# A change to a kernel

A Trainium2 kernel in raw Bass. Each change is traced through the code before it is run; then its result is given, and at the end why.

## The inputs

From the reference program:

~~~python
D_MODEL = 2048
BATCH = 1
SEQ = 128
DEPTH = 2
DEC_BATCH = 1
DEC_SEQ = 256
PAST_LEN = 128
GRID_W = 64
HEAD_DIM = 64
ATTN_W = D_MODEL // 2
N_HEADS = ATTN_W // HEAD_DIM
N_KV_HEADS = 4
GQA_GROUP = N_HEADS // N_KV_HEADS
KV_W = N_KV_HEADS * HEAD_DIM
POOL_W = D_MODEL // 4
POOL_WINDOWS = (2, 4, 8, 16)
POOL_GROUPS = len(POOL_WINDOWS)
POOL_GW = POOL_W // POOL_GROUPS
CONV_W = D_MODEL // 4
CONV_K = 31
MIX_W = ATTN_W + POOL_W + CONV_W
IN_W = ATTN_W + 2 * KV_W + POOL_W + 2 * CONV_W
WINDOW = 128
BLOCK = 128
D_FF = 4 * D_MODEL
ROPE_BASE = 10000.0
EPS = 1e-6
NEG = -1e30
kernel_name = 'hybrid_pool_swa_conformer_flow_step'
_drawn_inputs = setup_inputs
def setup_inputs(seed: int = 0) -> dict:
    key = jax.random.key(seed)
    ks = jax.random.split(key, 24)
    def nrm(k, shape, scale):
        return jax.random.normal(k, shape, jnp.float32) * scale
    return {
        'x_prompt': nrm(ks[0], (BATCH, SEQ, D_MODEL), 1.0),
        'x_sample': nrm(ks[1], (DEC_BATCH, DEC_SEQ, D_MODEL), 1.0),
        'cache_k': nrm(ks[2], (DEC_BATCH, DEPTH, PAST_LEN, N_KV_HEADS, HEAD_DIM), 1.0),
        'cache_v': nrm(ks[3], (DEC_BATCH, DEPTH, PAST_LEN, N_KV_HEADS, HEAD_DIM), 1.0),
        'c': nrm(ks[4], (DEC_BATCH, D_MODEL), 1.0),
        'c_ctx': nrm(ks[5], (D_MODEL,), 1.0),
        'w_ada': nrm(ks[6], (DEPTH, D_MODEL, 6 * D_MODEL), D_MODEL ** -0.5),
        'b_ada': nrm(ks[7], (DEPTH, 6 * D_MODEL), 0.02),
        'g_pre1': 1.0 + nrm(ks[8], (DEPTH, D_MODEL), 0.02),
        'g_post1': 1.0 + nrm(ks[9], (DEPTH, D_MODEL), 0.02),
        'g_pre2': 1.0 + nrm(ks[10], (DEPTH, D_MODEL), 0.02),
        'g_post2': 1.0 + nrm(ks[11], (DEPTH, D_MODEL), 0.02),
        'w_in': nrm(ks[12], (DEPTH, D_MODEL, IN_W), D_MODEL ** -0.5),
        'sink': nrm(ks[13], (DEPTH, N_HEADS), 0.5),
        'w_pool': nrm(ks[14], (DEPTH, POOL_GROUPS, POOL_GW, POOL_GW), POOL_GW ** -0.5),
        'pool_scale': 1.0 + nrm(ks[15], (DEPTH, POOL_W), 0.1),
        'conv_dw': nrm(ks[16], (DEPTH, CONV_K, CONV_W), CONV_K ** -0.5),
        'conv_b': nrm(ks[17], (DEPTH, CONV_W), 0.02),
        'conv_ln_g': 1.0 + nrm(ks[18], (DEPTH, CONV_W), 0.02),
        'conv_ln_b': nrm(ks[19], (DEPTH, CONV_W), 0.02),
        'w_conv_pw': nrm(ks[20], (DEPTH, CONV_W, CONV_W), CONV_W ** -0.5),
        'w_out': nrm(ks[21], (DEPTH, MIX_W, D_MODEL), MIX_W ** -0.5),
        'w_mlp1': nrm(ks[22], (DEPTH, D_MODEL, D_FF), D_MODEL ** -0.5),
        'w_mlp2': nrm(ks[23], (DEPTH, D_FF, D_MODEL), D_FF ** -0.5),
    }
def setup_inputs(seed=0):
    import zlib
    import numpy as np
    out = dict(_drawn_inputs(seed))
    spreads = {}
    factors = {'g_pre1': 2.946,
     'g_post1': 4.326,
     'g_pre2': 4.622,
     'g_post2': 4.843,
     'sink': 64.0,
     'conv_b': 7.116,
     'conv_ln_g': 8.0,
     'conv_ln_b': 8.0,
     'cache_k': 8.0,
     'cache_v': 8.0}
    for name, (base, spread) in spreads.items():
        noise = np.random.default_rng([zlib.crc32(name.encode()), seed]).standard_normal(out[name].shape)
        drawn = base * np.exp(spread * noise) if base else spread * noise
        out[name] = __import__('jax').numpy.asarray(drawn.astype(out[name].dtype))
    for name, factor in factors.items():
        out[name] = (out[name] * factor).astype(out[name].dtype)
    return out
~~~

## The kernel

This version passes the check below. Parts that the changes do not touch are left out, as marked.

~~~python
from contextlib import ExitStack
import concourse.bass as bass
from concourse import mybir
F32 = mybir.dt.float32
F32R = mybir.dt.float32r
ALU = mybir.AluOpType
ACT = mybir.ActivationFunctionType
AX_X = mybir.AxisListType.X
P = 128
D = 2048
DEPTH = 2
CTX, LAT = 128, 256
TOK = CTX + LAT
GROUPS = ((0, 0, CTX), (1, CTX, TOK))
DT = D // P
# ... lines 16 to 18 left out
TAPS = 31
CONV_UNITS = 26
# ... lines 21 to 26 left out
CHUNK = 8
CHUNKS = D_FF // P // CHUNK
NC = 512
TT = TOK // P
Q_IN, Q_OUT, Q_MLP = 0, 12, 20
Q_CHUNK = 8
Q_LAYER = Q_MLP + CHUNKS * Q_CHUNK
B_IN, B_MLP = 0, 12
# ... lines 35 to 49 left out
WIDE_BLOCKS = ({0: ((0, 20, 1), (1, 0, 2), (1, 1, 2)), 4: ((1, 8, 3), (1, 9, 3), (1, 10, 3))},
               {0: ((1, 20, 1),), 4: ()})
def half_of_quad(layer, lo, blocks=3):
    return {k: 2 * s + h for s in range(min(blocks, len(WIDE_BLOCKS[layer][lo]))) for h, k in enumerate(WIDE_QUADS[s])}
def blocks_of_chunk(layer, lo, blocks=3):
    return min(blocks, len(WIDE_BLOCKS[layer][lo]))
def turn_quad(layer, lo, blocks=3):
    n = blocks_of_chunk(layer, lo, blocks)
    return WIDE_TURNS[n - 1] if n else None
def turns_before(layer, lo, i):
    return i + (TURNS + layer * (LATE_TURNS + 1) + lo)
def wide_before(layer, lo, i, slot):
    return i * len(WIDE_BLOCKS[layer][lo]) + (ADA_WIDE * layer + 3 * lo * (1 - layer) + slot)
# ... lines 63 to 69 left out
BANK_ACC, BANK_ADA = 4, 7
# ... lines 71 to 78 left out
LAT_BANKS = ((0, 1), (2, 7), (4, 5), (6, 3))
# ... lines 80 to 84 left out
STEPS = [(pair, what) for pair in range(HEADS // 2) for what in range(3)]
LAST = len(STEPS)
AHEAD = 4
ADA_STEPS = 3 * (ADA_BLOCKS - ADA_MIX) // 2
ROW_CHUNKS = (256, 384, 512, 896)
def taps_at(u):
    done = [min(4 * TAPS, -(-4 * TAPS * max(v, 0) // CONV_UNITS)) for v in (u, u + 1)]
# ... lines 92 to 98 left out
        self.engine, self.sem, self.n = engine, sem, 0
# ... lines 100 to 107 left out
def backbone(nc, x_prompt, x_sample, cache_k, cache_v, c, c_ctx, w_ada, b_ada, g_pre1, g_post1, g_pre2,
# ... lines 109 to 111 left out
    with ctx:
# ... lines 113 to 130 left out
        h_hi = new("h_hi", [DT, TOK], F32R)
        h_lo = new("h_lo", [DT, TOK], F32R)
# ... lines 133 to 137 left out
        full = new("full", [DT, TOK])
        hid_hi = at("hid_hi", [CHUNK, TOK], F32R, t_at)
        hid_lo = at("hid_lo", [CHUNK, TOK], F32R, t_at + 4 * CHUNK * TOK)
# ... lines 141 to 179 left out
        rot = at("rot", [4, LAT], F32, t_off(prob_n))
        ck = at("ck", [256], F32, t_off(prob_n + 4 * LAT))
        k_out = at("k_out", [256], F32, t_off(prob_n + 4 * LAT + 256))
        cos_t = at("cos_t", [LAT], F32, t_off(2 * prob_n))
        sin_t = at("sin_t", [LAT], F32, t_off(2 * prob_n + LAT))
# ... lines 185 to 188 left out
        rot2 = at("rot2", [4, LAT], F32, t_off(o_pw))
# ... lines 190 to 220 left out
        ps = ctx.enter_context(nc.psum_tensor("ps", [P, 8, 512], F32))
        gate_rows = nc.dram_tensor("gate_rows", [2 * DEPTH, 2, D], F32).ap()
        def sems(names):
            return [sem(n) for n in names.split()]
        raw_landed = [sem(f"raw_landed{s}") for s in range(SLOTS)]
        ada_landed = [sem(f"ada_landed{s}") for s in range(SLOTS)]
        aside_landed = [sem(f"aside_landed{s}") for s in range(SLOTS)]
        hi_ready, lo_ready, unit_used, acc_free = sems("hi_ready lo_ready unit_used acc_free")
        acc_done, acc_added, side_done, side_free = sems("acc_done acc_added side_done side_free")
        f_done, f_added, f_squared, gates_turned, gates_copied, rows_stored, gates_landed, gate_done, coefs_ready = sems(
            "f_done f_added f_squared gates_turned gates_copied rows_stored gates_landed gate_done coefs_ready")
# ... lines 232 to 237 stand in the diff
        rows_landed, sinks_landed, consts_ready = sems("rows_landed sinks_landed consts_ready")
        prompt_landed, sample_landed = sems("prompt_landed sample_landed")
        rows_turned, cond_raw, cond_sig, cond_ready, x_turned, x_copied = sems(
            "rows_turned cond_raw cond_sig cond_ready x_turned x_copied")
        x_updated, full_ready, h_hi_ready, h_ready = sems("x_updated full_ready h_hi_ready h_ready")
        conv_w_landed, pads_ready, sig_ready, conv_ready, ln_sum, cen_ready, csq_ready, csq_used = sems(
            "conv_w_landed pads_ready sig_ready conv_ready ln_sum cen_ready csq_ready csq_used")
        glu_ready, edge_landed = sems("glu_ready edge_landed")
        masks_ready = sem("masks_ready")
        lnv_ready, lnstd_ready, ln_ready, silu_sig, conv_act, pw_ready, pw_hi, pw_done = sems(
            "lnv_ready lnstd_ready ln_ready silu_sig conv_act pw_ready pw_hi pw_done")
        pool_summed, pooled, pool_mm, pool_hi, pool_done = sems("pool_summed pooled pool_mm pool_hi pool_done")
        rope_landed, cachev_landed, kv_turned, v_ready, ck_turned, ck_taken, kd_ready, kv_out = sems(
            "rope_landed cachev_landed kv_turned v_ready ck_turned ck_taken kd_ready kv_out")
        s_ready, nb_ready, s_read, p_ready, rden_ready, pn_ready, t_ready, pt_ready, o_ready, o_taken, o_hi, o_done = sems(
            "s_ready nb_ready s_read p_ready rden_ready pn_ready t_ready pt_ready o_ready o_taken o_hi o_done")
        relu_ready, sqh_ready, hidh_ready, hid_ready, facc_zero = sems("relu_ready sqh_ready hidh_ready hid_ready facc_zero")
        y_stored, c_landed, c_turned = sems("y_stored c_landed c_turned")
        dve_chain, pool_chain = sems("dve_chain pool_chain")
        def quad(layer, phase):
            return layer * Q_LAYER + phase
        def blk(layer, phase):
            return layer * B_LAYER + phase
        def per_token(t, n, lo=0, hi=TOK):
            return t[:, lo:hi].unsqueeze(1).to_broadcast([P, n, hi - lo])
        def wide(w, j):
            return w[:, j % 4, :, :].rearrange("p a b -> p (a b)").rearrange("p (k n) -> p k n", k=2)
        def tokens(t):
            return slice(P * t, P * t + P)
        def ctx_turned(p, g):
            return 8 * (p - 1) + g + 1
# ... lines 269 to 277 stand in the diff
            def load_unit(j, q, src, skew=0):
                sp.wait_ge(lo_ready, 4 * q + (j - 3 + skew))
                sp.dma_start(raw[:, j % 4, :, :], src).then_inc(raw_landed[j % 4], 16)
            def load_wide(j, q, w, layer, row, col, wait=True):
                if wait:
# ... lines 283 to 290 left out
            def load_ada_late(b, j):
                sp.wait_ge(ada_used, wide_before(0, 4, 3, 2) * 8 + (4 * (ADA_BLOCKS + b) + j - 3))
                src = w_ada[1, 1024 * b + 2 * P * j:1024 * b + 2 * P * j + 2 * P, LATE_BLOCK * NC:LATE_BLOCK * NC + NC]
                sp.dma_start(wide(ada_raw, j), src.rearrange("(k p) n -> p k n", p=P)).then_inc(ada_landed[j], 16)
            def load_ada_wide(layer, lo, i, b, j):
                sp.wait_ge(ada_used, wide_before(layer, lo, i, 0) * 8 + (4 * (ADA_BLOCKS + b) + j - 3))
                of, begin, step = WIDE_BLOCKS[layer][lo][b // 2]
                src = w_ada[of, 1024 * (b % 2) + 2 * P * j:1024 * (b % 2) + 2 * P * j + 2 * P, bass.ds(i * (step * NC) + begin * NC, NC)]
# ... lines 299 to 301 left out
            def load_blocks(layer, w, q, col, ada, first_ada=False):
                for j in range(8):
                    load_unit(j, q, part(w, layer, 512 * (j % 4), col + UC * (j // 4)))
                    if ada is not None and j >= 4:
                        load_ada(0, ada, 0, j % 4)
                    elif ada is not None and not first_ada:
                        load_ada(0, ada - 2, 1, j)
# ... lines 309 to 399 left out
        def _(pool):
# ... lines 401 to 410 left out
            def ctx_lows(p):
                for g in range(4):
                    kts = slice(4 * g, 4 * g + 4)
# ... lines 414 to 417 left out
                    nc.gpsimd.tensor_tensor(h_lo[:, kts, tokens(0)], full[:, kts, tokens(0)], h_hi[:, kts, tokens(0)].bitcast(F32),
                                            ALU.subtract).then_inc(ctx_lo, 1)
            for layer in range(DEPTH):
                if layer == 0:
                    pool.wait_ge(h_ready, 8)
                else:
                    ctx_lows(2 * layer)
                    pool.wait_ge(ctx_lo, 4 * 2 * layer)
                    pool.wait_ge(norm_lo, 4 * 2 * layer)
# ... lines 427 to 443 left out
                pool.wait_ge(acc_free, blk(layer, 6))
# ... lines 445 to 470 left out
                done = layer * LAST
                def normalise(s):
                    n, k = (TOK if STEPS[s][1] else CTX), s % 2
                    pool.wait_ge(rden_ready, done + s + 1)
                    nc.gpsimd.tensor_tensor(prob[:, k, :, 0:n], prob[:, k, :, 0:n], rden[:, k, :].unsqueeze(2).to_broadcast([P, 2, n]),
                                            ALU.mult).then_inc(pn_ready, 1)
                def out_low(s):
                    pair, what = STEPS[s]
                    pool.wait_ge(o_hi, done + s + 1)
                    nc.gpsimd.tensor_tensor(h_lo[:, pair, tokens(what)], o_sb[:, s % 2, :], h_hi[:, pair, tokens(what)].bitcast(F32),
                                            ALU.subtract).then_inc(o_done, 1)
# ... lines 482 to 487 left out
                pool.wait_ge(ctx_lo, 4 * (2 * layer + 1))
                pool.wait_ge(norm_lo, 4 * (2 * layer + 1))
# ... lines 490 to 493 left out
        def _(act):
            def w_high(j, q, to=None):
                act.wait_ge(raw_landed[j % 4], 16 * (q + (j // 4 + 1)))
                dst = w_hi if to is None else to
                nc.scalar.activation(dst[:, j % 4, :, :], raw[:, j % 4, :, :], ACT.Copy).then_inc(hi_ready, 1)
# ... lines 499 to 527 left out
            def copy_out(pair, tile):
                nc.scalar.activation(z[:, bass.ds(tile, 2), :], ps[:, 2 * pair:2 * pair + 2, 0:TOK], ACT.Copy).then_inc(acc_free, 1)
            def two_out(tile):
                return {3: lambda: copy_out(0, tile), 7: lambda: copy_out(1, tile + 2)}
            def h_high(i):
                act.wait_ge(full_ready, i + 1)
                nc.scalar.activation(h_hi[:, 2 * i:2 * i + 2, :], full[:, 2 * i:2 * i + 2, :], ACT.Copy).then_inc(h_hi_ready, 1)
# ... lines 535 to 553 left out
            def modulate(kt, a, b, src, layer, k, shift):
                return nc.scalar.activation(full[:, kt, a:b], src, ACT.Identity, scale=coef[:, k, kt, a // P > 0:(a // P > 0) + 1],
                                            bias=mods[:, layer, shift + kt, a // P > 0:(a // P > 0) + 1])
            def modulate_ctx(p, g, *how):
                act.wait_ge(xt_ready, ctx_turned(p, g))
                for i in range(4):
                    last = modulate(4 * g + i, 0, CTX, ps[:, CTX_BANKS[g], P * i:P * i + P], *how)
                last.then_inc(full_act, 1)
            def modulate_lat(p, g, *how):
                act.wait_ge(xt_ready, lat_turned(p, g))
# ... lines 564 to 569 stand in the diff
            def high_lat(p, g):
                act.wait_ge(full_act, lat_full(p, g))
                act.wait_ge(full_dve, lat_full(p, g))
                nc.scalar.activation(h_hi[:, 4 * g:4 * g + 4, CTX:TOK], full[:, 4 * g:4 * g + 4, CTX:TOK], ACT.Copy).then_inc(norm_hi, 1)
            def close_stage(r, q, layer, k, shift):
                p, how = r + 1, (layer, k, shift)
# ... lines 576 to 582 left out
                square_x(r, 1)
                square_f(r, 3, 2)
                root_x(p, 1)
                root_f(r, 2)
                act.wait_ge(coefs_ready, 2 * r + 2)
                modulate_ctx(p, 0, *how)
# ... lines 589 to 597 stand in the diff
                act.wait_ge(unit_used, 4 * q + 4)
                w_high(3, q + 1)
                high_ctx(p, 2)
                modulate_lat(p, 2, *how)
                high_lat(p, 2)
                high_ctx(p, 3)
                modulate_lat(p, 3, *how)
                high_lat(p, 3)
# ... lines 606 to 623 left out
            for g in range(12):
                b, j = divmod(g, 4)
                act.wait_ge(x_turned, g + 1)
                nc.scalar.activation(full[:, 4 * j:4 * j + 4, P * b:P * b + P],
                                     ps[:, X_BANKS[g % 2], :].rearrange("p (t n) -> p t n", n=P), ACT.Copy).then_inc(x_copied, 1)
# ... lines 629 to 633 left out
            for layer in range(DEPTH):
# ... lines 635 to 642 left out
                else:
                    with act.Fori(0, 2) as i:
                        eight_units(quad(layer, Q_IN) + i * 2, two_out(i * 4 + CA0))
                act.wait_ge(acc_free, blk(layer, 4))
                nc.scalar.activation(z[:, CG0:CG0 + 4, :], z[:, CG0:CG0 + 4, :], ACT.Sigmoid).then_inc(sig_ready, 1)
                for k, tile in enumerate((PU0, K0, Q0)):
                    eight_units(quad(layer, Q_IN + 4) + k * 2, two_out(tile))
# ... lines 650 to 671 left out
                nc.scalar.activation(vt[:, 2, :], ps[:, 5, 0:256], ACT.Copy).then_inc(v_ready, 1)
                nc.scalar.activation(k_out[:, :], ps[:, 5, 256:512], ACT.Copy).then_inc(v_ready, 1)
                store_gates(2 * layer)
                for t in range(4):
                    act.wait_ge(pw_ready, 4 * layer + t + 1)
                    nc.scalar.activation(h_hi[:, 12 + t, :], ps[:, t, 0:TOK], ACT.Copy).then_inc(pw_hi, 1)
                done = layer * LAST
                def exps(s):
                    pair, what = STEPS[s]
                    n, k = (TOK if what else CTX), s % 2
                    act.wait_ge(nb_ready, done + s + 1)
                    if done + s >= 2:
                        act.wait_ge(t_ready, done + s - 1)
# ... lines 685 to 689 left out
                def out_high(s):
                    pair, what = STEPS[s]
                    act.wait_ge(o_taken, done + s + 1)
                    nc.scalar.activation(h_hi[:, pair, tokens(what)], o_sb[:, s % 2, :], ACT.Copy).then_inc(o_hi, 1)
                def side_copy(n, t):
                    if t < 2:
                        act.wait_ge(side_done, 8 * layer + 2 * n + t + 1)
                    else:
                        act.wait_ge(unit_used, 4 * (quad(layer, Q_OUT) + n) + 4)
# ... lines 699 to 701 left out
                    nc.scalar.activation(dst, ps[:, BANK_ACC + t, :], ACT.Copy).then_inc(side_free, 1)
# ... lines 703 to 724 left out
                def relu_out(pair, tile, ch, b):
                    hidden = ch * 4 + b
                    nc.scalar.activation(z[:, 16:18, :], ps[:, 2 * pair:2 * pair + 2, 0:TOK], ACT.Relu).then_inc(acc_free, 1)
                    act.wait_ge(acc_free, blk(layer, B_MLP + 1) + ch * B_CHUNK + b)
                    act.wait_ge(hid_ready, hidden + (32 * layer + 1))
                    nc.scalar.activation(z[:, 18:20, :], z[:, 16:18, :], ACT.Square).then_inc(sqh_ready, 1)
                    act.wait_ge(sqh_ready, hidden + (32 * layer + 1))
                    nc.scalar.activation(hid_hi[:, bass.ds(tile, 2), :], z[:, 18:20, :], ACT.Copy).then_inc(hidh_ready, 1)
# ... lines 733 to 746 left out
                act.wait_ge(hid_ready, 32 * (layer + 1) + 1)
# ... lines 748 to 755 left out
        def _(dve):
            chain = Chain(dve, dve_chain)
            nc.vector.memset(rden[:, 0, 1:2], 0.0).then_inc(hid_ready, 1)
            for i in range(TT):
                nc.vector.memset(row_sum[:, i // 2, i % 2:i % 2 + 1], 0.0).then_inc(acc_added, 1)
            def w_low(j, q, spare=False, skew=0):
                high, low = (e_hi, e_lo) if spare else (w_hi, w_lo)
                dve.wait_ge(hi_ready, 4 * q + (j + 1 + skew))
                nc.vector.tensor_tensor(low[:, j % 4, :, :], raw[:, j % 4, :, :], high[:, j % 4, :, :].bitcast(F32),
                                        ALU.subtract).then_inc(lo_ready, 1)
# ... lines 766 to 781 left out
            def products(block, b, j, mark0, turned, turns, slot):
                n, k0 = block * 2 + (ADA_BLOCKS + b), mark0 + 3 * (4 * b + j)
                begin = b % 2 == 0 and j == 0
# ... lines 785 to 816 left out
            def chunk_mods(layer, lo, i, n):
                for slot in range(n):
                    of, begin, step = WIDE_BLOCKS[layer][lo][slot]
                    block_mods(turns_before(layer, lo, i), n, slot, of, i * (4 * step) + 4 * begin)
            def eight_units(q, before=None, after=None, prefetch=8):
                for j in range(8):
# ... lines 823 to 826 left out
                    for f in (after or {}).get(j, ()):
# ... lines 828 to 866 left out
            def modulate(kt, a, b, src, layer, k, shift):
                return nc.vector.tensor_scalar(full[:, kt, a:b], src, coef[:, k, kt, a // P > 0:(a // P > 0) + 1],
                                               mods[:, layer, shift + kt, a // P > 0:(a // P > 0) + 1], ALU.mult, ALU.add)
            def modulate_ctx(p, g, *how):
                dve.wait_ge(xt_ready, ctx_turned(p, g))
                for i in range(4):
                    last = modulate(4 * g + i, 0, CTX, ps[:, CTX_BANKS[g], P * i:P * i + P], *how)
                last.then_inc(full_dve, 1)
            def modulate_lat(p, g, *how):
                dve.wait_ge(xt_ready, lat_turned(p, g))
# ... lines 877 to 882 stand in the diff
                nc.vector.tensor_tensor(h_lo[:, kts, CTX:TOK], full[:, kts, CTX:TOK], h_hi[:, kts, CTX:TOK].bitcast(F32),
                                        ALU.subtract).then_inc(norm_lo, 1)
            def last_quad(r, n):
                return quad(r // 2, Q_OUT + 4 if r % 2 == 0 else Q_MLP + (CHUNKS - 1) * Q_CHUNK + 4) + n
            def close_stage(r, before, layer, k, shift, q):
                p, how = r + 1, (layer, k, shift)
# ... lines 889 to 895 left out
                    sum_squares_x(r, t - 1)
                    sum_squares_f(r, t)
                    norm_x(p, t - 1)
                    update_x(r, t)
                dve.wait_ge(coefs_ready, 2 * r + 2)
# ... lines 901 to 909 stand in the diff
                for g in (2, 3):
                    modulate_lat(p, g, *how)
                    low_lat(p, g)
            def turned_gates(r, bank, col):
                dve.wait_ge(gates_turned, r + 1)
# ... lines 915 to 948 left out
            def rows_mods(n):
                tile = DT * (n % 2) + 4 * (n // 2)
                dve.wait_ge(ada_turned, 2 * n + 2)
                for b in range(2):
                    kts = slice(tile + 2 * b, tile + 2 * b + 2)
                    nc.vector.tensor_tensor(mods[:, 0, kts, :],
                                            ps[:, ADA_FIRST[n % 2], 4 * b:4 * b + 4].rearrange("p (t g) -> p t g", g=2),
                                            pb[:, 0, kts].unsqueeze(2).to_broadcast([P, 2, 2]), ALU.add).then_inc(mods_ready, 1)
            def first_rows(c):
                quad_kts = slice(4 * c, 4 * c + 4)
# ... lines 959 to 971 left out
                for i in (2 * c, 2 * c + 1):
                    kts = slice(2 * i, 2 * i + 2)
# ... lines 974 to 976 left out
                    nc.vector.tensor_tensor(h_lo[:, kts, :], full[:, kts, :], h_hi[:, kts, :].bitcast(F32),
                                            ALU.subtract).then_inc(h_ready, 1)
# ... lines 979 to 983 left out
            for layer in range(DEPTH):
# ... lines 985 to 1016 left out
                for i in range(3):
                    after = {j: [lambda c=c: tap(c) for c in taps_at(8 * i + j)] for j in range(8)}
# ... lines 1019 to 1028 left out
                def center():
                    dve.wait_ge(ln_sum, layer + 1)
                    chain.link(nc.vector.tensor_scalar(rstd[:, :], ps[:, BANK_SUM, 0:TOK], 1.0 / 512, None, ALU.mult))
                    nc.vector.tensor_tensor(act_in[:, :, :], conv[:, :, :], per_token(rstd, 4), ALU.subtract).then_inc(cen_ready, 1)
# ... lines 1033 to 1053 left out
                def pool_low():
                    for g in range(4):
                        dve.wait_ge(pool_hi, 4 * layer + g + 1)
                        nc.vector.scalar_tensor_tensor(out=h_lo[:, 8 + g, :], in0=ps[:, g, 0:TOK],
                                                       scalar=pa[:, layer, POOL_S + g:POOL_S + g + 1],
                                                       in1=h_hi[:, 8 + g, :].bitcast(F32), op0=ALU.mult, op1=ALU.subtract).then_inc(pool_done, 1)
# ... lines 1060 to 1082 left out
                after = {j: [lambda c=c: tap(c) for c in taps_at(24 + j)] for j in range(8)}
# ... lines 1084 to 1091 left out
                for t in range(4):
                    dve.wait_ge(pw_hi, 4 * layer + t + 1)
                    nc.vector.tensor_tensor(h_lo[:, 12 + t, :], ps[:, t, 0:TOK], h_hi[:, 12 + t, :].bitcast(F32), ALU.subtract).then_inc(pw_done, 1)
                dve.wait_ge(masks_ready, 2 * (layer + 1))
                done = layer * LAST
                def stats(s):
                    pair, what = STEPS[s]
                    k = s % 2
                    dve.wait_ge(s_ready, done + s + 1)
# ... lines 1101 to 1107 left out
                    nc.vector.tensor_tensor(sink_in[:, k, :], nbias[:, k, :], nsinks[:, layer, 2 * pair:2 * pair + 2], ALU.subtract).then_inc(nb_ready, 1)
                def denominator(s):
                    k = s % 2
                    dve.wait_ge(p_ready, done + s + 1)
                    chain.link(nc.vector.tensor_tensor(row_sum[:, k, :], row_sum[:, k, :], sink_e[:, k, :], ALU.add))
                    nc.vector.reciprocal(rden[:, k, :], row_sum[:, k, :]).then_inc(rden_ready, 1)
                def turned_out(s):
                    pair, what = STEPS[s]
                    dve.wait_ge(t_ready, done + s + 1)
# ... lines 1117 to 1121 left out
                def take_out(s):
                    dve.wait_ge(o_ready, done + s + 1)
                    if done + s >= 2:
                        dve.wait_ge(o_done, done + s - 1)
# ... lines 1126 to 1171 left out
                def hidden_low(tile, n):
                    dve.wait_ge(hidh_ready, n + 1)
                    nc.vector.tensor_tensor(hid_lo[:, bass.ds(tile, 2), :], z[:, 18:20, :], hid_hi[:, bass.ds(tile, 2), :].bitcast(F32),
                                            ALU.subtract).then_inc(hid_ready, 1)
                def ada_products(lo, i, b, j, mark0):
                    products(wide_before(layer, lo, i, 0), b, j, mark0, flipped, turns_before(layer, lo, i), b // 2)
                def add_acc(ch, n, t):
# ... lines 1179 to 1181 left out
                    if t < 2:
                        dve.wait_ge(acc_done, ch * 8 + (56 * layer + 2 * n + t + 1))
                    else:
                        dve.wait_ge(unit_used, ch * (4 * Q_CHUNK) + 4 * quad(layer, Q_MLP + 4 + n) + 4)
                    dve.wait_ge(acc_added, i + 3)
                    dst = facc[:, place(n), t, :]
                    nc.vector.tensor_tensor(dst, dst, ps[:, BANK_ACC + t, :], ALU.add).then_inc(acc_added, 1)
                last_layer = layer == DEPTH - 1
                def mlp_quad(lo, i, k, mark0, adds=None, blocks=3):
                    ch, halves = i + lo, half_of_quad(layer, lo, blocks)
                    with_products = k + 1 in halves
                    late = with_products and k >= 4
                    for j in range(4):
                        if k == 3 and j == 3:
                            hidden_low(2 * k, ch * 4 + (k + 32 * layer))
                        tail = blocks < 3 and k == 6 and not last_layer
                        if tail and j == 3:
                            early_units(ch * Q_CHUNK + quad(layer, Q_MLP + k + 2))
# ... lines 1200 to 1203 left out
                        w_low(j, ch * Q_CHUNK + quad(layer, Q_MLP + k + 1), blocks < 3 and k == 6 and j < 3,
                              TAIL_SKEW if tail and j == 3 else 0)
                        if k < 3 and j == 3:
                            hidden_low(2 * k, ch * 4 + (k + 32 * layer))
                        if with_products and not (late and j == 2):
                            ada_products(lo, i, halves[k + 1], j, mark0)
                        if k == turn_quad(layer, lo, blocks) and j == 3:
                            chunk_mods(layer, lo, i, blocks_of_chunk(layer, lo, blocks))
                r, ch = 2 * layer + 1, CHUNKS - 1
                for lo, hi in PARTS:
                    n0, marks_each = chain.n, 12 * len(half_of_quad(layer, lo))
                    with dve.Fori(0, hi - lo) as i:
                        for k in range(Q_CHUNK):
# ... lines 1217 to 1220 left out
                    chain.n = n0 + (hi - lo) * marks_each
# ... lines 1222 to 1228 left out
                for k in range(4):
                    mlp_quad(lo, ch - lo, k, n1, None, 2)
                    if k == 0:
                        turned_gates(r, BANK_ADA, 0)
                dve.wait_ge(acc_added, 84 * (layer + 1) + 3)
                for n in range(3):
# ... lines 1235 to 1237 left out
                    mlp_quad(lo, ch - lo, 4 + n, n1, add_n, 2)
# ... lines 1239 to 1241 left out
                if not last_layer:
                    close_stage(r, other_chunks, layer + 1, 0, SH1, quad(layer + 1, 0))
                else:
                    for t in range(TT):
                        add_f(r, 3, t, other_chunks)
                        gate_f(r, 3, t)
                        sum_squares_f(r, t)
                        update_x(r, t)
# ... lines 1250 to 1258 stand in the diff
                                                    start=begin and k == 0 and i == 0, stop=end and k == 3 and i == 2)
                last.then_inc(unit_used, 1)
            def unit_tok(j, q, kt, hi, lo, t, begin, end, bank=BANK_ACC, spare=False):
                high, low = (e_hi, e_lo) if spare else (w_hi, w_lo)
                for k in range(2):
                    for i, (v, w) in enumerate(((hi, high), (lo, high), (hi, low))):
                        last = nc.tensor.matmul(ps[:, bank + t, :], v[:, kt + k, tokens(t)], wide(w, j)[:, k, :],
                                                start=begin and k == 0 and i == 0, stop=end and k == 1 and i == 2)
                return last
            def unit_all(j, q, kt, hi, lo, free, done, bank=BANK_ACC):
                pe.wait_ge(lo_ready, 4 * q + (j + 1))
                for t in range(TT):
                    if j == 0:
                        free(t)
                    last = unit_tok(j, q, kt, hi, lo, t, j == 0, j == 3, bank)
                    if done and j == 3 and t < 2:
                        last.then_inc(done, 1)
                last.then_inc(unit_used, 1)
# ... lines 1277 to 1280 left out
            def close_stage(r, q, kt0, hi, lo, free, beside=None, before=None, begun=0):
                for n in range(3):
                    for j in range(0 if n else begun, 4):
                        if before:
                            before(n, j)
                        unit_all(j, q + n, kt0 + 2 * j, hi, lo, (lambda t, n=n: free(n, t)), f_done, F_BANKS[n])
                        if beside:
                            beside(n, j)
                for t in range(TT):
                    free(3, t)
                    for j in range(4):
                        if t == 0:
                            pe.wait_ge(lo_ready, 4 * (q + 3) + (j + 1) + (TAIL_SKEW if j == 3 and r < 2 * DEPTH - 1 else 0))
                        last = unit_tok(j, q + 3, kt0 + 2 * j, hi, lo, t, j == 0, j == 3, F_BANKS[3], j < 3)
# ... lines 1295 to 1297 left out
                        last.then_inc(f_done, 1)
            def keep_warm(n, bank):
                for i in range(n):
                    nc.tensor.matmul(ps[:, bank, P:2 * P], ident[:, :], cond_all[:, 0:P], start=True, stop=True)
            def turn_block(t, kt, bank, col):
# ... lines 1303 to 1309 stand in the diff
                for g in range(4):
                    for i in range(4):
                        last = turn_block(0, 4 * g + i, CTX_BANKS[g], P * i)
                    last.then_inc(xt_ready, 1)
                pe.wait_ge(mods_ready, (TURNS, TURNS + ADA_WIDE - 1, TURNS + ADA_WIDE)[p - 1])
                pe.wait_ge(gates_copied, p)
                pe.wait_ge(xn_ready, 3 * (p - 1) + 2)
                turn_lat(1, 0)
                turn_lat(1, 1)
                keep_warm(FILL, LAT_BANKS[0][0])
# ... lines 1320 to 1331 stand in the diff
                batch = 0 if w < BATCHES[1][0] else 1
                first, n = BATCHES[batch]
                begin, end = w == first and v == 0, w == first + n - 1 and v == 3
                for u in (2 * v, 2 * v + 1):
                    pe.wait_ge(ada_landed[u % 4], 16 * (2 * w + u // 4 + 1 - ADA_ASIDE))
                if begin:
# ... lines 1338 to 1341 left out
                for u in (2 * v, 2 * v + 1):
                    for k in range(2):
                        g = 2 * (u % 2) + k
                        last = nc.tensor.matmul(ps[32 * g:32 * g + 32, BANK_ADA, :], cond_at(2 * u + k, w - first),
                                                wide(ada_raw, u)[:, k, :], start=begin, stop=end)
# ... lines 1347 to 1373 left out
            def turn_sums(blocks, n):
                pe.wait_ge(sums_folded, blocks + n)
                pe.wait_ge(mods_ready, blocks + TURNS)
                moving = cond[:, :, 2:2 + 2 * n].rearrange("p (t r) m -> p r t m", r=4)
                for r in range(4):
# ... lines 1379 to 1391 stand in the diff
                        after[j]()
            pe.wait_ge(consts_ready, 3)
            pe.wait_ge(c_landed, 32)
            nc.tensor.transpose(ps[:, BANK_SUM, 0:2 * DT], c_rows[0:2 * DT, :], ident[0:2 * DT, 0:2 * DT]).then_inc(c_turned, 1)
            pe.wait_ge(cond_ready, 1)
# ... lines 1397 to 1402 left out
            def turn_first_x(g):
                b, j = divmod(g, 4)
# ... lines 1405 to 1410 left out
            def unit_rows(u, part):
# ... lines 1412 to 1414 left out
                for k, t in ((part // 2, 2 * (part % 2)), (part // 2, 2 * (part % 2) + 1)):
                    for i, (w, v) in enumerate(((w_hi, h_hi), (w_hi, h_lo), (w_lo, h_hi))):
# ... lines 1417 to 1437 left out
            for u in range(PAIRS - 2, PAIRS):
                for part in range(4):
                    unit_rows(u, part)
            for layer in range(DEPTH):
                first = layer == 0
# ... lines 1443 to 1450 stand in the diff
                else:
                    two_blocks(quad(layer, Q_IN + 4), blk(layer, B_IN + 4), after={1: lambda: turn_sums(wide_before(0, 4, 3, 2), 1)})
                    with pe.Fori(1, 3) as i:
                        two_blocks(quad(layer, Q_IN + 4) + i * 2, blk(layer, B_IN + 4) + i * 2)
                def ln_sums():
# ... lines 1456 to 1468 left out
                two_blocks(quad(layer, Q_IN + 10), blk(layer, B_IN + 10), ADA_QKV // 2 + 3 if first else None,
                           after={2: turn_then_sums, 4: ln_squares})
# ... lines 1471 to 1479 left out
                for g in range(4):
                    pe.wait_ge(acc_free, blk(layer, B_MLP) - (1 if g < 2 else 0))
# ... lines 1482 to 1494 left out
                done = layer * LAST
                def scores(s):
                    pair, what = STEPS[s]
                    a, b = (TOK - LAT, 512) if what else (0, CTX)
                    if s:
                        pe.wait_ge(s_read, done + s)
                    for e in range(2):
                        half = slice(64 * e, 64 * e + 64)
                        last = nc.tensor.matmul(ps[:, e, 0:b - a], z[half, pair, P * what:P * what + P],
                                                kd[half, pair // 2, a:b], start=True, stop=True)
                    last.then_inc(s_ready, 1)
                def turn(s):
                    pair, what = STEPS[s]
                    pe.wait_ge(pn_ready, done + s + 1)
                    if done + s >= 1:
                        pe.wait_ge(pt_ready, done + s)
                    if done + s >= 2:
                        pe.wait_ge(o_taken, done + s - 1)
# ... lines 1513 to 1517 left out
                def mix(s):
                    pair, what = STEPS[s]
                    kv = pair // 2
                    blocks = (1, 2, 3) if what else (0,)
                    pe.wait_ge(pt_ready, done + min(s + 2, LAST))
                    if done + s >= 1:
                        pe.wait_ge(o_taken, done + s)
# ... lines 1525 to 1529 left out
                def side_piece(c):
# ... lines 1531 to 1536 left out
                    last = unit_tok(j, q, 8 + 2 * j, h_hi, h_lo, t, j == 0, j == 3)
# ... lines 1538 to 1541 left out
                def out_piece(c):
                    j, t = divmod(c - 48, TT)
                    q = quad(layer, Q_OUT + 4)
                    if t == 0:
                        pe.wait_ge(lo_ready, 4 * q + (j + 1))
                        pe.wait_ge(o_done, done + 6 * (j + 1))
                    if j == 0:
                        pe.wait_ge(side_free, 12 * layer + 9 + t + 1)
                    last = unit_tok(j, q, 2 * j, h_hi, h_lo, t, j == 0, False)
# ... lines 1551 to 1554 left out
                def step(i):
# ... lines 1556 to 1558 left out
                    ada = first and i < ADA_STEPS
                    if i < LAST:
                        scores(i)
                        any_piece(2 * i + AHEAD)
                        if ada:
# ... lines 1564 to 1568 left out
                    if i < LAST + 2:
# ... lines 1570 to 1572 left out
                        if ada and what == 0:
# ... lines 1574 to 1586 left out
                    step(i)
                def out_before(n, j):
                    if n == 0:
                        pe.wait_ge(o_done, done + LAST)
                def out_taken(n, t):
                    if n > 1:
# ... lines 1593 to 1623 stand in the diff
                    if k == 0:
                        pe.wait_ge(mods_ready, TURNS + (wide_before(0, 4, 3, 0) if layer == 0 else ADA_WIDE + 4))
                        turn_gates(r, 3, BANK_ADA, 0)
                    if k == 1:
                        pe.wait_ge(gates_copied, r + 1)
                def last_hidden(n, j):
                    if n == 0:
                        pe.wait_ge(hid_ready, 32 * (layer + 1) - 3 + j + 1)
                def last_taken(n, t):
                    if n == 0:
                        pe.wait_ge(acc_added, 84 * (layer + 1) + t + 1)
                    elif n > 1:
                        pe.wait_ge(f_added, 12 * r + 3 * (n - 2) + t + 1)
                def last_beside(n, j):
                    if 4 + n == turn_quad(layer, lo, 2) and j == 2:
                        turn_sums(wide_before(layer, lo, ch - lo, 0), blocks_of_chunk(layer, lo, 2))
                close_stage(r, quad(layer, Q_MLP) + ch * Q_CHUNK + 4, 0, hid_hi, hid_lo, last_taken, last_beside, last_hidden)
# ... lines 1641 to 1645 left out
_OUTS = [(1, CTX, D), (1, LAT, D), (1, DEPTH, CTX, KV_HEADS, HD), (1, DEPTH, CTX, KV_HEADS, HD)]
def shape_tables():
# ... lines 1648 to 1650 left out
    token = np.arange(LAT)
    pos = np.stack([token // grid_w, token % grid_w]).astype(np.float32)
    cos, sin = np.empty((P, LAT), np.float32), np.empty((P, LAT), np.float32)
# ... lines 1654 to 1658 left out
    for g, w in enumerate(POOL_WINDOWS):
        for s, length in enumerate((CTX, LAT)):
# ... lines 1661 to 1680 left out
~~~

## The check

Each version is built for the chip and then run in the instruction-level simulator with its race detector on. The run must end, and the outputs must be finite and agree with the reference within bounds. A version can fail by a data race, a semaphore race, a deadlock, NaN or inf, wrong values, a read of memory that it has not written, or a refusal by the build. The simulator fills memory that was never written with NaN and refuses most reads of bytes that still belong to an earlier tile.

## Change 1, to the kernel above

~~~diff
--- before.py
+++ after.py
@@ -232,6 +232,7 @@
         sum_f_ready, std_f_ready, x_squared, sum_x_ready, std_x_ready, xn_ready = sems(
             "sum_f_ready std_f_ready x_squared sum_x_ready std_x_ready xn_ready")
         xt_ready, full_act, full_dve, norm_hi, norm_lo, ctx_hi, ctx_lo = sems("xt_ready full_act full_dve norm_hi norm_lo ctx_hi ctx_lo")
+        first_full, first_hi, first_lo = sems("first_full first_hi first_lo")
         x0_squared, x0_var, x0_std, x0_ready = sems("x0_squared x0_var x0_std x0_ready")
         ada_used, ada_copied, ada_turned, mods_ready, sums_flipped, sums_folded = sems(
             "ada_used ada_copied ada_turned mods_ready sums_flipped sums_folded")
@@ -269,9 +270,9 @@
         def lat_turned(p, g):
             return 8 * (p - 1) + 4 + g + 1
         def ctx_full(p, g):
-            return 6 * (p - 1) + g // 2 + 1
+            return 6 * (p - 1) + (1 if g < 2 else 3)
         def lat_full(p, g):
-            return 6 * (p - 1) + 2 + g + 1
+            return 6 * (p - 1) + (3 + g if g else 2)
         block = ctx.enter_context(nc.Block())
         @block.sync
         def _(sp):
@@ -564,6 +565,15 @@
                 for i in range(2):
                     last = modulate(4 * g + i, CTX, TOK, ps[:, LAT_BANKS[g][0], LAT * i:LAT * i + LAT], *how)
                 last.then_inc(full_act, 1)
+            def first_lat(p, *how):
+                act.wait_ge(xt_ready, lat_turned(p, 0))
+                modulate(0, CTX, TOK, ps[:, LAT_BANKS[0][0], 0:LAT], *how).then_inc(first_full, 1)
+                act.wait_ge(first_full, 2 * p)
+                nc.scalar.activation(h_hi[:, 0:2, CTX:TOK], full[:, 0:2, CTX:TOK], ACT.Copy).then_inc(first_hi, 1)
+                modulate(2, CTX, TOK, ps[:, LAT_BANKS[0][0], LAT:2 * LAT], *how).then_inc(full_act, 1)
+                act.wait_ge(full_act, lat_full(p, 0))
+                act.wait_ge(full_dve, lat_full(p, 0))
+                nc.scalar.activation(h_hi[:, 2:4, CTX:TOK], full[:, 2:4, CTX:TOK], ACT.Copy).then_inc(norm_hi, 1)
             def high_ctx(p, g):
                 act.wait_ge(full_dve if g % 2 else full_act, ctx_full(p, g))
                 nc.scalar.activation(h_hi[:, 4 * g:4 * g + 4, 0:CTX], full[:, 4 * g:4 * g + 4, 0:CTX], ACT.Copy).then_inc(ctx_hi, 1)
@@ -589,9 +599,8 @@
                 square_x(r, 2)
                 high_ctx(p, 0)
                 root_x(p, 2)
+                first_lat(p, *how)
                 modulate_ctx(p, 2, *how)
-                modulate_lat(p, 0, *how)
-                high_lat(p, 0)
                 high_ctx(p, 1)
                 modulate_lat(p, 1, *how)
                 high_lat(p, 1)
@@ -877,6 +886,14 @@
                 for i in range(2):
                     last = modulate(4 * g + 2 + i, CTX, TOK, ps[:, LAT_BANKS[g][1], LAT * i:LAT * i + LAT], *how)
                 last.then_inc(full_dve, 1)
+            def first_lat(p, *how):
+                dve.wait_ge(xt_ready, lat_turned(p, 0))
+                modulate(1, CTX, TOK, ps[:, LAT_BANKS[0][1], 0:LAT], *how).then_inc(first_full, 1)
+                modulate(3, CTX, TOK, ps[:, LAT_BANKS[0][1], LAT:2 * LAT], *how).then_inc(full_dve, 1)
+                for kts, ready, count, done in ((slice(0, 2), first_hi, p, first_lo), (slice(2, 4), norm_hi, 4 * p - 3, norm_lo)):
+                    dve.wait_ge(ready, count)
+                    nc.vector.tensor_tensor(h_lo[:, kts, CTX:TOK], full[:, kts, CTX:TOK], h_hi[:, kts, CTX:TOK].bitcast(F32),
+                                            ALU.subtract).then_inc(done, 1)
             def low_lat(p, g):
                 dve.wait_ge(norm_hi, 4 * (p - 1) + g + 1)
                 kts = slice(4 * g, 4 * g + 4)
@@ -901,9 +918,8 @@
                 modulate_ctx(p, 1, *how)
                 sum_squares_x(r, 2)
                 norm_x(p, 2)
+                first_lat(p, *how)
                 modulate_ctx(p, 3, *how)
-                modulate_lat(p, 0, *how)
-                low_lat(p, 0)
                 modulate_lat(p, 1, *how)
                 low_lat(p, 1)
                 w_low(3, q)
@@ -1250,9 +1266,11 @@
                     dve.wait_ge(x_updated, 36)
         @block.tensor
         def _(pe):
-            def unit(j, q, pair, kt, hi, lo, begin, end):
+            def unit(j, q, pair, kt, hi, lo, begin, end, second_half=None):
                 pe.wait_ge(lo_ready, 4 * q + (j + 1))
                 for k in range(4):
+                    if k == 2 and second_half:
+                        second_half()
                     for t in range(2):
                         for i, (w, v) in enumerate(((w_hi, hi), (w_hi, lo), (w_lo, hi))):
                             last = nc.tensor.matmul(ps[:, 2 * pair + t, 0:TOK], w[:, j % 4, k, P * t:P * t + P], v[:, kt + k, :],
@@ -1303,7 +1321,8 @@
                 return nc.tensor.matmul(ps[:, bank, col:col + P], x[:, t, P * kt:P * kt + P], diag[:, t, :], start=True, stop=True)
             def turn_lat(t, g):
                 for i in range(4):
-                    last = turn_block(t, 4 * g + i, LAT_BANKS[g][i // 2], LAT * (i % 2) + P * (t - 1))
+                    side, slot = divmod(i, 2) if g else (i % 2, i // 2)
+                    last = turn_block(t, 4 * g + i, LAT_BANKS[g][side], LAT * slot + P * (t - 1))
                 return last
             def turn_x(p):
                 pe.wait_ge(xn_ready, 3 * (p - 1) + 1)
@@ -1320,12 +1339,19 @@
                 pe.wait_ge(xn_ready, 3 * (p - 1) + 3)
                 turn_lat(2, 0).then_inc(xt_ready, 1)
                 turn_lat(2, 1).then_inc(xt_ready, 1)
+            def turn_rest(p):
                 for g in (2, 3):
                     pe.wait_ge(full_act, ctx_full(p, 2 * g - 4))
                     pe.wait_ge(full_dve, ctx_full(p, 2 * g - 3))
                     turn_lat(1, g)
                     turn_lat(2, g).then_inc(xt_ready, 1)
             def h_wait(p, j):
+                if j == 0:
+                    pe.wait_ge(ctx_lo, 4 * (p - 1) + 1)
+                    pe.wait_ge(full_act, lat_full(p, 0))
+                    pe.wait_ge(full_dve, lat_full(p, 0))
+                    pe.wait_ge(first_lo, p)
+                    return
                 pe.wait_ge(ctx_lo, 4 * (p - 1) + j + 1)
                 pe.wait_ge(norm_lo, 4 * (p - 1) + j + 1)
             def ada_pair(w, v):
@@ -1379,13 +1405,13 @@
                     last = nc.tensor.matmul(ps[32 * r:32 * r + 32, BANK_ADA, MOD:MOD + 8 * n], fold[:, :], moving[:, r, :, :],
                                             start=True, stop=True)
                 last.then_inc(ada_turned, 1)
-            def two_blocks(q, b, ada=None, ready=None, after=None):
+            def two_blocks(q, b, ada=None, ready=None, after=None, second_half=None):
                 for j in range(8):
                     if j % 4 == 0 and not (isinstance(b, int) and b + j // 4 <= 1):
                         pe.wait_ge(acc_free, b + (j // 4 - 1))
                     if ready and j < 4:
                         ready(j)
-                    unit(j, q, j // 4, 4 * (j % 4), h_hi, h_lo, j % 4 == 0, j % 4 == 3)
+                    unit(j, q, j // 4, 4 * (j % 4), h_hi, h_lo, j % 4 == 0, j % 4 == 3, second_half if j == 0 else None)
                     if ada is not None and j % 2:
                         ada_pair(ada, j // 2)
                     if after and j in after:
@@ -1443,8 +1469,9 @@
                 if first:
                     two_blocks(2, 2, ADA_CU // 2)
                 else:
-                    with pe.Fori(0, 2) as i:
-                        two_blocks(quad(layer, Q_IN) + i * 2, blk(layer, B_IN) + i * 2, None, lambda j: h_wait(2 * layer, j))
+                    two_blocks(quad(layer, Q_IN), blk(layer, B_IN), None, lambda j: h_wait(2 * layer, j),
+                               {0: lambda: turn_rest(2 * layer)}, lambda: pe.wait_ge(norm_lo, 4 * (2 * layer - 1) + 1))
+                    two_blocks(quad(layer, Q_IN + 2), blk(layer, B_IN + 2))
                 if first:
                     for i in range(3):
                         two_blocks(Q_IN + 4 + 2 * i, B_IN + 4 + 2 * i, ADA_QKV // 2 + i)
@@ -1593,31 +1620,37 @@
                         pe.wait_ge(f_added, 24 * layer + 3 * (n - 2) + t + 1)
                 close_stage(2 * layer, quad(layer, Q_OUT + 4), 0, h_hi, h_lo, out_taken, before=out_before, begun=3)
                 turn_x(2 * layer + 1)
-                def mlp_up(lo, i, k, blocks=3):
+                def mlp_up(lo, i, k, blocks=3, opening=False):
                     ch = i + lo
                     q, b = ch * Q_CHUNK + quad(layer, Q_MLP + k), ch * B_CHUNK + blk(layer, B_MLP)
                     for j in range(4):
                         if j == 0:
                             pe.wait_ge(acc_free, b + (k - 1))
-                        if k == 0:
+                        if opening:
                             h_wait(2 * layer + 1, j)
-                        unit(j, q, k % 2, 4 * j, h_hi, h_lo, j == 0, j == 3)
+                        unit(j, q, k % 2, 4 * j, h_hi, h_lo, j == 0, j == 3,
+                             (lambda: pe.wait_ge(norm_lo, 4 * (2 * layer) + 1)) if opening and j == 0 else None)
+                        if opening and j == 0:
+                            turn_rest(2 * layer + 1)
                         if k == turn_quad(layer, lo, blocks) and j == 2:
                             turn_sums(wide_before(layer, lo, i, 0), blocks_of_chunk(layer, lo, blocks))
+                def mlp_chunk(lo, i, opening=False):
+                    ch = i + lo
+                    for k in range(4):
+                        mlp_up(lo, i, k, opening=opening and k == 0)
+                    for n in range(4):
+                        q, k = ch * Q_CHUNK + quad(layer, Q_MLP + 4 + n), 4 + n
+                        for j in range(4):
+                            if n == 0:
+                                pe.wait_ge(hid_ready, ch * 4 + (32 * layer + 1 + j + 1))
+                            unit_all(j, q, 2 * j, hid_hi, hid_lo,
+                                     lambda t: pe.wait_ge(acc_added, ch * 12 + (84 * layer + 3 * n + t + 1)), acc_done)
+                            if k == turn_quad(layer, lo) and j == 2:
+                                turn_sums(wide_before(layer, lo, i, 0), blocks_of_chunk(layer, lo))
+                mlp_chunk(0, 0, True)
                 for lo, hi in PARTS:
-                    with pe.Fori(0, hi - lo) as i:
-                        ch = i + lo
-                        for k in range(4):
-                            mlp_up(lo, i, k)
-                        for n in range(4):
-                            q, k = ch * Q_CHUNK + quad(layer, Q_MLP + 4 + n), 4 + n
-                            for j in range(4):
-                                if n == 0:
-                                    pe.wait_ge(hid_ready, ch * 4 + (32 * layer + 1 + j + 1))
-                                unit_all(j, q, 2 * j, hid_hi, hid_lo,
-                                         lambda t: pe.wait_ge(acc_added, ch * 12 + (84 * layer + 3 * n + t + 1)), acc_done)
-                                if k == turn_quad(layer, lo) and j == 2:
-                                    turn_sums(wide_before(layer, lo, i, 0), blocks_of_chunk(layer, lo))
+                    with pe.Fori(0 if lo else 1, hi - lo) as i:
+                        mlp_chunk(lo, i)
                 ch, r = CHUNKS - 1, 2 * layer + 1
                 for k in range(4):
                     mlp_up(lo, ch - lo, k, 2)
~~~

### Trace

1. Hunks in order.
 - Three new semaphores: `first_full`, `first_hi`, `first_lo`.
 - `ctx_full` and `lat_full` are renumbered.
 - ACT gains `first_lat`: it modulates tiles 0 and 2 from bank 0 and makes `h_hi` in halves 0:2 and 2:4.
 - The ACT `close_stage` puts it before `modulate_ctx(p, 2)`, replacing `modulate_lat`/`high_lat` of group 0.
 - DVE gains a twin `first_lat` (tiles 1 and 3 from bank 1, then two `h_lo` subtracts), placed before `modulate_ctx(p, 3)`.
 - PE: `unit` gets a hook at k == 2. `turn_lat` interleaves group 0 over its two banks. `turn_rest` is split from `turn_x`. `h_wait` at j == 0 changes.
 - PE: `two_blocks` passes the hook on. The layer-1 `Fori(0, 2)` is unrolled. MLP chunk 0 is peeled off as `mlp_chunk(0, 0, True)`.

2. Counts. Do the new formulas match the issue order? ACT increments `full_act` per stage in the order ctx 0, first_lat, ctx 2, lat 1, lat 2, lat 3, giving 1 to 6. `ctx_full` gives 1 for g = 0 and 3 for g = 2; `lat_full` gives 2, 4, 5, 6. DVE follows ctx 1, first_lat, ctx 3, lat 1, 2, 3, the same numbers on `full_dve`. For p = 3 the base is 12, and each stage adds six to each semaphore. `norm_hi` and `norm_lo` still get one increment per group, so DVE's `4 * p - 3` equals 4(p-1)+1.

3. Bank layout. With g = 0, `(i % 2, i // 2)` sends tile 0 to bank 0 slot 0, tile 1 to bank 1 slot 0, tile 2 to bank 0 slot 1, and tile 3 to bank 1 slot 1. ACT reads tile 0 at `0:LAT` and tile 2 at `LAT:2 * LAT` of bank 0; DVE reads tiles 1 and 3 likewise in bank 1. ACT and DVE therefore read different banks. `keep_warm` writes bank 0 columns 128:256, which t = 2 slot 0 rewrites before `xt_ready` rises. Other groups keep `divmod`, matching `modulate_lat`. The layouts agree.

4. Is `first_full` a semaphore race, with two engines incrementing it? ACT has made exactly p increments when it waits for 2p, so DVE must have made p. DVE's increment p+1 needs `xt_ready` of the next stage, far behind ACT's wait. No other set of increments can meet the wait.

5. Data order inside `first_lat`. ACT's copy of tiles 0:2 reads `full` tile 0 (its own) and tile 1 (DVE's); the 2p wait covers both. DVE's first subtract waits for `first_hi` at p, which follows that wait. ACT's second copy waits for `full_act` and `full_dve` at `lat_full(p, 0)`, so tiles 2 and 3 are complete; DVE's second subtract waits on `norm_hi` behind it. Every reader has a semaphore to its writer, as the Trainium skill's Vector page demands even on one engine.

6. Operands of the first unit. Unit j = 0 has kt = 0, and k = 0, 1 read tiles 0 and 1 over all tokens. `ctx_lo` at 4(p-1)+1 covers the context columns of tiles 0 to 3, and `first_lo` at p covers the latent ones. At k == 2 the hook waits for `norm_lo` at 4(p-1)+1: `4 * (2 * layer - 1) + 1` for p = 2·layer, and `4 * (2 * layer) + 1` for p = 2·layer+1. Tiles 2 and 3 are covered.

7. Does unit 0 overwrite banks still being read? It accumulates into banks 0 and 1 (pair 0). `h_wait` requires `full_act` and `full_dve` at `lat_full(p, 0)`, incremented by the second modulates. The first modulates are covered transitively by `first_lo`, behind `first_hi` and `first_full`. `start` clears bits only in its own bank and quadrants, by the PSUM page, so transposes elsewhere cannot disturb this group.

8. `turn_rest` after unit 0. It writes banks 4, 5 and then 6, 3. The g = 2 waits are `full_act` 1 and `full_dve` 1, meaning ctx 0 and ctx 1; the g = 3 waits are 3 and 3, meaning ctx 2 and ctx 3. CTX_BANKS is left out, but each wait still denotes the same context groups as before. Bank 3 is next written by pair 1: j = 4 in `two_blocks`, or k = 1 in the MLP. Both follow the j = 3 wait for `norm_lo` 4(p-1)+4, which puts lat 3's reads behind it. Bank 2 and bank 7 of lat 1 are likewise freed: pair 1 is later, and a `turn_sums` at j == 2 follows the wait for 4(p-1)+3.

9. Can it deadlock, since lat 2 and 3 now wait for unit 0? Unit 0 needs `lo_ready` 4q+1, `ctx_lo` first group, `first_lo`, and `norm_lo` first. The DVE `close_stage` shows only `w_low(3, q)` late, while the last quad's `TAIL_SKEW` wait shows the next quad's early units counted beforehand. `first_lo` needs `xt_ready` of lat 0, which `turn_x` still gives. The ACT chain to `high_ctx(p, 0)` and `first_lat` precedes any wait on lat 2. DVE reaches `modulate_lat(p, 2)` only after lat 1 and `w_low(3, q)`; its `hi_ready` comes from ACT's `w_high(3, q + 1)`, after `high_lat(p, 1)` and `unit_used` of the finished stage. None of these needs `turn_rest`. `turn_rest` itself waits for ctx 2 and 3, issued right after `first_lat`. No cycle forms.

10. Completeness of `turn_rest`. p = 1 and p = 3 run it in the opening `mlp_up`. p = 2 runs it in layer 1 through `after` key 0, invoked as `after[j]()`. The `turn_x` call for p = 2 is among left-out lines; layer 0's first stage uses `h_ready`, not this path. `x` is rewritten only by the next stage, long after this PE work.

11. Unrolled loops. For layer 1, `b` is now the int `blk(1, 0)`, above 1, so the `acc_free` wait remains; the second call uses Q_IN + 2 and B_IN + 2, the old i = 1 values. The peeled chunk has i = 0, lo = 0. WIDE_BLOCKS keys 0 and 4 suggest the parts; `Fori(0 if lo else 1, hi - lo)` then runs 1, 2, 3 for lo = 0 and from 0 for lo = 4. ACT and DVE loops keep their trips, and every chunk expression still uses ch = i + lo. Dropping `h_wait` in later chunks loses nothing: the opening waited for all four groups. `ch` and `r` are reassigned afterwards, and `lo` remains the last part's.

12. Writing `h_hi` and `h_lo` early: lat 0 needs `xn_ready` for all three token tiles, hence every matmul of the closing stage. Readers of the old contents are finished. New operands use engines and memories already legal for these instructions; three semaphores are small against the 256 on the core, of which some are reserved.

13. Forecast: the riskiest access is unit 0 reading tiles 2 and 3 while DVE finishes them; the hook's `norm_lo` wait closes it. The bank 0 and 1 reuse is closed by the `full_act` and `full_dve` waits. Nothing traced fails; what remains is left-out lines of `close_stage`.

Verdict before the run: it passes the check (chance of passing: 87 in 100).

### Result

The version passed the check. It also gave the right result on a Trainium2 chip.

## Why change 1 passed

A near version failed with a data race:

~~~text
PsumBankConflict: PSUM bank conflict (core 0): Activation READ(ps) and the earlier DVE READ(ps) both use PSUM bank 0, partitions 0-31, and nothing orders them: the earlier instruction is DVE instruction #625 and engine Activation is only synchronized with DVE instructions through #624.
[cut]
~~~

From that version to this one:

~~~diff
--- before.py
+++ after.py
@@ -571,5 +571,5 @@
                 act.wait_ge(first_full, 2 * p)
                 nc.scalar.activation(h_hi[:, 0:2, CTX:TOK], full[:, 0:2, CTX:TOK], ACT.Copy).then_inc(first_hi, 1)
-                modulate(2, CTX, TOK, ps[:, LAT_BANKS[0][1], 0:LAT], *how).then_inc(full_act, 1)
+                modulate(2, CTX, TOK, ps[:, LAT_BANKS[0][0], LAT:2 * LAT], *how).then_inc(full_act, 1)
                 act.wait_ge(full_act, lat_full(p, 0))
                 act.wait_ge(full_dve, lat_full(p, 0))
@@ -889,5 +889,5 @@
             def first_lat(p, *how):
                 dve.wait_ge(xt_ready, lat_turned(p, 0))
-                modulate(1, CTX, TOK, ps[:, LAT_BANKS[0][0], LAT:2 * LAT], *how).then_inc(first_full, 1)
+                modulate(1, CTX, TOK, ps[:, LAT_BANKS[0][1], 0:LAT], *how).then_inc(first_full, 1)
                 modulate(3, CTX, TOK, ps[:, LAT_BANKS[0][1], LAT:2 * LAT], *how).then_inc(full_dve, 1)
                 for kts, ready, count, done in ((slice(0, 2), first_hi, p, first_lo), (slice(2, 4), norm_hi, 4 * p - 3, norm_lo)):
@@ -1322,5 +1322,6 @@
             def turn_lat(t, g):
                 for i in range(4):
-                    last = turn_block(t, 4 * g + i, LAT_BANKS[g][i // 2], LAT * (i % 2) + P * (t - 1))
+                    side, slot = divmod(i, 2) if g else (i % 2, i // 2)
+                    last = turn_block(t, 4 * g + i, LAT_BANKS[g][side], LAT * slot + P * (t - 1))
                 return last
             def turn_x(p):
~~~

The riskiest place is `first_lat`, where Activation and DVE start together on `xt_ready` at `lat_turned(p, 0)` and read group 0 with nothing ordering them.

The rule that decides it is on the Trainium skill's PSUM page, and the message agrees with it. Two engines must not touch one PSUM bank in one 32-partition quadrant at once, two reads and disjoint columns included.

The line that keeps it right is `side, slot = divmod(i, 2) if g else (i % 2, i // 2)`. With `LAT_BANKS[0]` being (0, 1), tiles 0 and 2 go to bank 0, read only by Activation, and tiles 1 and 3 to bank 1, read only by DVE.

In the near version tiles 0 and 1 both sat in bank 0. Activation read `0:LAT`, and DVE read `LAT:2 * LAT` of `LAT_BANKS[0][0]`. Activation's wait on `first_full` came only after its own read. The message names bank 0, an Activation read and DVE instruction #625. The pair is likely `modulate(0, ...)` and `modulate(1, ...)`, since it gives no tile names.

Beyond that, `first_lo` and the `second_half` wait on `norm_lo` cover the first unit's tiles 0 and 1, then 2 and 3.

The trace in hindsight. Step 3 decided it: working out the interleaved columns gave "ACT and DVE therefore read different banks", which is exactly what the near version lacked. The recount holds: `full_act` runs ctx 0, group 0, ctx 2, lat 1, lat 2, lat 3 as 1 to 6, and `first_full` reaches 2p.

Step 9 inferred the early `lo_ready` count from the `TAIL_SKEW` wait, step 8 lacked `CTX_BANKS`, and step 10 placed the p = 2 call of `turn_x` among left-out lines. Step 11 inferred `PARTS`. The pass settles these doubts for the simulator, and the chip run gave the right result.

To carry over. When a PSUM group's reads are split between Activation and DVE without a wait between them, work out the bank of every tile from the writer's column formula and check that no bank is read by both engines, even at disjoint columns.
